# A change to a kernel

A Trainium2 kernel in Tile for eight cores. Each change is traced through the code before it is run; then its result is given, and at the end why.

## The inputs

From the reference program:

~~~python
D_MODEL = 1024
BATCH = 1
SEQ = 1024
DEPTH = 1
CONV_W = D_MODEL
CONV_K = 3
M_HEADS = 8
M_V = D_MODEL
M_DV = M_V // M_HEADS
M_DK = M_DV // 2
M_QK = M_HEADS * M_DK
QK_CONV_K = 4
CHUNK = 64
P_HEADS = 8
N_KEYS = 128
N_EXPERTS = N_KEYS * N_KEYS
P_TOPK = 16
P_DQ = 256
P_DKH = P_DQ // 2
P_BLOCK = 128
EPS = 1e-6
_IN_SIZES = (CONV_W, CONV_W, CONV_W, M_QK, M_QK, M_V, M_V, M_HEADS, M_HEADS, D_MODEL, D_MODEL)
IN_WIDTH = sum(_IN_SIZES)
SPLIT_IDX = tuple(int(s) for s in np.cumsum(_IN_SIZES)[:-1])
kernel_name = "hybrid_conv_mlstm_peer_block"
_drawn_inputs = setup_float32
def setup_float32(seed: int = 0) -> dict:
    key = jax.random.key(0)
    ks = jax.random.split(key, 24)
    L, D = DEPTH, D_MODEL
    def nrm(k, shape, scale):
        return jax.random.normal(k, shape, jnp.float32) * scale
    return {
        "x": nrm(ks[0], (BATCH, SEQ, D), 1.0),
        "c": nrm(ks[1], (BATCH, D), 1.0),
        "w_ada": nrm(ks[2], (L, D, 6 * D), 0.2 * D ** -0.5),
        "b_ada": nrm(ks[3], (L, 6 * D), 0.02),
        "norm1_pre": 1.0 + nrm(ks[4], (L, D), 0.05),
        "norm1_post": 1.0 + nrm(ks[5], (L, D), 0.05),
        "w_in": nrm(ks[6], (L, D, IN_WIDTH), D ** -0.5),
        "conv_a_w": nrm(ks[7], (L, CONV_K, CONV_W), CONV_K ** -0.5),
        "conv_qk_w": nrm(ks[8], (L, QK_CONV_K, 2 * M_QK), QK_CONV_K ** -0.5),
        "b_igate": nrm(ks[9], (L, M_HEADS), 0.1),
        "b_fgate": jnp.linspace(3.0, 6.0, M_HEADS, dtype=jnp.float32)[None, :] + nrm(ks[10], (L, M_HEADS), 0.1),
        "mh_norm_w": 1.0 + nrm(ks[11], (L, M_V), 0.05),
        "w_branch_a": nrm(ks[12], (L, CONV_W, D), CONV_W ** -0.5),
        "w_branch_m": nrm(ks[13], (L, M_V, D), M_V ** -0.5),
        "w_out": nrm(ks[14], (L, D, D), D ** -0.5),
        "norm2_pre": 1.0 + nrm(ks[15], (L, D), 0.05),
        "norm2_post": 1.0 + nrm(ks[16], (L, D), 0.05),
        "peer_wq": nrm(ks[17], (L, D, P_HEADS * P_DQ), D ** -0.5),
        "peer_subkeys": nrm(ks[18], (L, P_HEADS, 2, N_KEYS, P_DKH), P_DKH ** -0.5),
        "peer_u": nrm(ks[19], (L, N_EXPERTS, D), D ** -0.5),
        "peer_v": nrm(ks[20], (L, N_EXPERTS, D), D ** -0.5),
    }
def setup_float32(seed=0):
    import zlib
    import numpy as np
    out = dict(_drawn_inputs(seed))
    spreads = {}
    factors = {'norm1_pre': 3.208,
     'norm1_post': 4.194,
     'b_igate': 200.0,
     'mh_norm_w': 7.074,
     'norm2_post': 8.0}
    for name, (base, spread) in spreads.items():
        noise = np.random.default_rng([zlib.crc32(name.encode()), seed]).standard_normal(out[name].shape)
        drawn = base * np.exp(spread * noise) if base else spread * noise
        out[name] = __import__('jax').numpy.asarray(drawn.astype(out[name].dtype))
    for name, factor in factors.items():
        out[name] = (out[name] * factor).astype(out[name].dtype)
    return out
def setup_inputs():
    return {k: jnp.asarray(v).astype(jnp.bfloat16) for k, v in setup_float32(0).items()}
~~~

## The kernel

This version passes the check below. Parts that the changes do not touch are left out, as marked.

~~~python
import math
import concourse.bass as bass
import concourse.tile as tile
from concourse import mybir
from concourse.kernels.custom_comms.mesh import tile_mesh_allgather_device, tile_mesh_alltoall_device
AL = mybir.AluOpType
AF = mybir.ActivationFunctionType
F32 = mybir.dt.float32
F32R = mybir.dt.float32r
F16 = mybir.dt.float16
BF = mybir.dt.bfloat16
I32 = mybir.dt.int32
AX = mybir.AxisListType
RG = [list(range(8))]
KB = 1024
EPS = 1e-6
LN32 = math.log(32.0)
CORES = ("core_a", "core_b", "hbm")
def input_shard_spec():
    return {
        "peer_u": (None, CORES, None),
        "peer_v": (None, CORES, None),
        "w_ada": (None, CORES, None),
    }
def dbg(name, ap):
    pass
def kernel(tc, ins, outs):
    nc = tc.nc
    pid = nc.partition_id()
    V, S, G, PE = nc.vector, nc.scalar, nc.gpsimd, nc.tensor
    with tc.sbuf_pool(name="big", bufs=1) as big, tc.psum_pool(name="ps", bufs=4) as ps:
        uid = [0]
        def T(shape, dtype, off, name):
            return big.tile(shape, dtype, name=name, offset=int(off))
        def PB(tag, dtype=F32, width=None):
            uid[0] += 1
            return ps.tile([128, width or (2048 // mybir.dt.size(dtype))], dtype, name=f"ps{uid[0]}", tag=tag)
        HIT = [(T([128, 8, n, 128], F16, 2 * k0 * KB, f"HI{k0}"), k0) for k0, n in ((0, 2), (2, 2), (4, 4))]
        LOT = [(T([128, 8, 4, 128], F16, (16 + 2 * k0) * KB, f"LO{k0}"), k0) for k0 in (0, 4)]
        def kt_of(tiles, k):
            t_, k0 = [p for p in tiles if p[1] <= k][-1]
            return t_[:, :, k - k0, :]
        WADA = T([128, 16, 128], BF, 64 * KB, "WADA")
        WADB = T([128, 32, 128], BF, 56 * KB, "WADB")
        WA = T([128, 8, 1024], BF, 80 * KB, "WA")
        WM = T([128, 8, 1024], BF, 96 * KB, "WM")
        WO = T([128, 8, 1024], BF, 112 * KB, "WO")
        WIN = T([128, 8, 1040], BF, 128 * KB, "WIN")
        SMALL = 176.5 * KB
        cur = [SMALL]
        def A(shape, dtype, name):
            n = 1
            for s in shape[1:]:
                n *= s
            b = (n * mybir.dt.size(dtype) + 31) // 32 * 32
            t = T(shape, dtype, cur[0], name)
            cur[0] += b
            assert cur[0] <= 207.5 * KB, (name, cur[0] / KB)
            return t
        p1 = [144.5 * KB]
        def P1(shape, dtype, name):
            n = 1
            for s in shape[1:]:
                n *= s
            b = (n * mybir.dt.size(dtype) + 31) // 32 * 32
            t = T(shape, dtype, p1[0], name)
            p1[0] += b
            assert p1[0] <= SMALL, (name, p1[0] / KB)
            return t
# ... lines 70 to 76 left out
        XO = T([128, 1024], BF, 76 * KB, "XO")
        cb = A([128, 1], BF, "cb")
        WIF = A([128, 8, 16], BF, "WIF")
        gb = A([128, 2], BF, "gb")
        wada_r = ins["w_ada"][0].rearrange("p (j n) -> p j n", n=128)
        def ld(**kw):
            return tc.keep_in_program_order(nc.sync.dma_start(**kw))
        def queue_behind(ins_, other):
            tc.add_manual_dep(ins_.ins, other.ins.name,
                              mybir.DependencyInfo(mybir.DependencyClass.NoSync, mybir.DependencyReason.DATA),
                              reason="issue order")
        def lnexp():
            return tc.keep_in_program_order(S.preload_act_table_set("natural_log_exp_and_others"))
        ld(out=cb[:], in_=ins["c"][:, bass.ds(pid * 128, 128)].rearrange("o p -> p o"))
        ld(out=XO[:], in_=ins["x"][0][bass.ds(pid * 128, 128), :])
        ld(out=WADA[:], in_=wada_r[:, 0:16, :])
        ld(out=rows[56:64, :], in_=vec("norm1_pre", 128))
        ld(out=rows[8:56, :], in_=vec("b_ada", 128))
        wr = ins["w_in"][0].rearrange("(k p) n -> p k n", p=128)
        def win(dst, src, w):
            ld(out=WIN[:, :, dst : dst + w], in_=wr[:, :, bass.ds(src, w)])
        def after(dst, src):
            return V.tensor_copy(dst, src)
        win(0, pid * 64 + 3072, 64)
        win(64, pid * 64 + 3584, 64)
        wsq = lambda n: ins[n][0].rearrange("(k p) n -> p k n", p=128)
        identf = A([128, 128], F32, "identf")
        G.memset(identf[:], 1.0)
        G.affine_select(out=identf[:], in_=identf[:], pattern=[[-1, 128]], base=0, channel_multiplier=1,
                        compare_op=AL.is_equal, fill=0.0)
        onesf = A([128, 128], F32, "onesf")
        G.memset(onesf[:], 1.0)
        triuf = A([128, 128], F32, "triuf")
        triu_c = G.affine_select(out=triuf[:], in_=onesf[:], pattern=[[1, 128]], base=0, channel_multiplier=-1,
                        compare_op=AL.is_ge, fill=0.0)
        queue_behind(G.dma_start(out=rows2[91:95, 0:64], in_=ins["conv_qk_w"][0][:, bass.ds(pid * 64, 64)]), triu_c)
        queue_behind(G.dma_start(out=rows2[91:95, 64:128], in_=ins["conv_qk_w"][0][:, bass.ds(pid * 64 + 512, 64)]), triu_c)
        queue_behind(G.dma_start(out=rows2[88:91, :], in_=ins["conv_a_w"][0][:, bass.ds(pid * 128, 128)]), triu_c)
        queue_behind(G.dma_start(out=gb[:, 0:1], in_=ins["b_igate"][:, bass.ds(pid, 1)].to_broadcast([128, 1])), triu_c)
        queue_behind(G.dma_start(out=gb[:, 1:2], in_=ins["b_fgate"][:, bass.ds(pid, 1)].to_broadcast([128, 1])), triu_c)
        identb = A([128, 128], BF, "identb")
        cst_b = V.tensor_copy(identb[:], identf[:])
        identh = A([128, 128], F16, "identh")
        cst_h = V.tensor_copy(identh[:], identf[:])
        triuh = A([128, 128], F16, "triuh")
        V.tensor_copy(triuh[:], triuf[:])
        onesh = A([128, 128], F16, "onesh")
        V.memset(onesh[:], 1.0)
        onesr = A([128, 128], F32R, "onesr")
# ... lines 126 to 135 left out
        eps_c, leps_c, lhalf_c, one_c = (cst[:, j : j + 1] for j in range(4))
        S.preload_act_table_set("natural_log_exp_and_others")
        cc_ = A([128, 1], F32, "cc_")
        cpc = V.tensor_copy(cc_[:], cb[:])
        queue_behind(cpc, cst_b)
        queue_behind(cpc, cst_h)
        se = A([128, 1], F32, "se")
        se_exp = S.activation(out=se[:], in_=cc_[:], func=AF.Exp, scale=-1.0)
        V.tensor_scalar(out=se[:], in0=se[:], scalar1=1.0, scalar2=None, op0=AL.add)
        V.reciprocal(se[:], se[:])
        V.tensor_mul(out=se[:], in0=se[:], in1=cc_[:])
        sil = A([128, 2], F16, "sil")
        V.tensor_copy(sil[:, 0:1], se[:])
        V.tensor_tensor(out=sil[:, 1:2], in0=se[:], in1=sil[:, 0:1], op=AL.subtract)
        def ada_part(W, n, name, stream=None):
            pa = PB("a")
            for j in range(n):
                PE.matmul(pa[:, 2 * j : 2 * j + 2], lhsT=W[:, j, :], rhs=sil[:], start=True, stop=True)
            mine = A([128, n], F32, name + "m")
            red = V.tensor_reduce(out=mine[:], in_=pa[:, 0 : 2 * n].rearrange("p (j two) -> p j two", two=2), axis=AX.X, op=AL.add)
            every = A([128, 8, n], F32, name + "e")
            tile_mesh_allgather_device(tc, every[:], mine[:], "R p f -> S p R f", replica_groups=RG, stream=stream)
            out = A([128, n], F32, name)
            return (mine, red), out, lambda: V.tensor_reduce(out=out[:], in_=every[:].rearrange("p r n -> p n r"), axis=AX.X, op=AL.add)
        (ada1m, ada1_red), ada1, ada1_sum = ada_part(WADA, 16, "ada1")
        after(WIN[0:1, 0, 128:129], ada1m[0:1, 0:1])
        win(128, pid * 128 + 4096, 128)
        ld(out=WIF[:], in_=wr[:, :, 6144:6160])
        ada1_sum()
        sqj = T([128, 1024], BF, 78 * KB, "sqj")
        ssx = A([128, 1], F32, "ssx")
        rsx = A([128, 1], F32, "rsx")
        queue_behind(S.activation(out=sqj[:], in_=XO[:], func=AF.Square, accum_out=ssx[:]), se_exp)
        S.activation(out=rsx[:], in_=ssx[:], func=AF.Ln, scale=1.0 / 1024, bias=eps_c)
        S.activation(out=rsx[:], in_=rsx[:], func=AF.Exp, scale=-0.5)
        dg = A([128, 128], F32, "dg")
        dgi = V.tensor_scalar(out=dg[:], in0=identf[:], scalar1=rsx[:, 0:1], scalar2=None, op0=AL.mult)
        queue_behind(ada1_red, dgi)
        pr = PB("a")
        PE.matmul(pr[:, 0:128], lhsT=onesf[:], rhs=dg[:], start=True, stop=True)
        rst = A([128, 128], F32, "rst")
        S.copy(rst[:], pr[:, 0:128])
        pxo = PB("b", BF)
        for k in range(8):
            PE.transpose(pxo[:, k * 128 : (k + 1) * 128], XO[:, k * 128 : (k + 1) * 128], identb[:])
        xn = T([128, 8, 128], F32, 80 * KB, "xn")
        V.tensor_tensor(out=xn[:], in0=pxo[:].rearrange("p (a b) -> p a b", a=8), in1=rst[:].unsqueeze(1).to_broadcast([128, 8, 128]), op=AL.mult)
        xoT = A([128, 8, 128], BF, "xoT")
        pt = PB("a", BF)
# ... lines 185 to 194 left out
        tmpa = A([128, 8], F32, "tmpa")
        V.tensor_tensor(out=B1, in0=ada1[:, 0:8], in1=cols[:, 8:16], op=AL.add)
        V.tensor_tensor(out=tmpa[:], in0=ada1[:, 8:16], in1=cols[:, 16:24], op=AL.add)
        V.scalar_tensor_tensor(out=A1, in0=tmpa[:], scalar=1.0, in1=cols[:, 56:64], op0=AL.add, op1=AL.mult)
        h32 = T([128, 8, 128], F32, 84 * KB, "h32")
        HL = [T([128, n, 128], F16, (88 + k0 / 4) * KB, f"HL{k0}") for k0, n in ((0, 2), (2, 2), (4, 4))]
        hl = lambda k: HL[min(k // 2, 2)][:, k if k < 2 else k - 2 if k < 4 else k - 4, :]
        HL2 = [T([128, 4, 128], F16, (124 + j) * KB, f"HL2{j}") for j in range(2)]
        def affine(eng, out, k):
            if eng is S:
                S.activation(out=out, in_=xn[:, k, :], func=AF.Identity, scale=A1[:, k : k + 1], bias=B1[:, k : k + 1])
            else:
                return eng.tensor_scalar(out=out, in0=xn[:, k, :], scalar1=A1[:, k : k + 1], scalar2=B1[:, k : k + 1],
                                         op0=AL.mult, op1=AL.add)
        last_h32 = None
        for k in range(8):
            r_ = affine(S if k in (1, 3, 6) else V, hl(k), k)
        gate = after(WIN[0:1, 0, 272:273], HL[2][0:1, 0, 0:1])
        win(272, pid * 128 + 5120, 128)
        for k in range(8):
            r_ = affine(S if k in (2, 5, 7) else V, h32[:, k, :], k)
            if k not in (2, 5, 7):
                queue_behind(r_, gate)
                last_h32 = r_
        tc.keep_in_program_order(S.copy(xoT[:], pxo[:].rearrange("p (a b) -> p a b", a=8)))
        pidv = V.partition_id()
        for j in range(2):
            wif = V.tensor_copy(WIN[:, :, 256 + j : 257 + j], WIF[:, :, bass.ds(pidv + 8 * j, 1)])
            queue_behind(wif, last_h32)
        for src, k0 in zip(HL, (0, 2, 4)):
            n = 4 if k0 == 4 else 2
            V.tensor_tensor(out=HL2[k0 // 4][:, k0 % 4 : k0 % 4 + n, :], in0=h32[:, k0 : k0 + n, :], in1=src[:], op=AL.subtract)
        flat = lambda t: t[:].rearrange("p r k t -> p r (k t)")
        gath = [(flat(dst), src[:].rearrange("p k t -> p (k t)")) for src, (dst, _) in zip(HL + HL2, HIT + LOT)]
        with tc.collective(replica_groups=RG, shared_outs=[o for o, _ in gath], sems=5) as cc:
            incs = [cc.remote_dma_broadcast_einops(o, i_, remote_sem=cc.sems[n], repeat="R p f -> S p R f")
                    for n, (o, i_) in enumerate(gath)]
            for n, (o, _) in enumerate(gath):
                cc.wait_inc(cc.sems[n], incs[n], acquire=[o])
        def half(dst, name, n, src=None):
            for j in range(n):
                w = 8 // n
                if src is not None:
                    after(dst[0:1, j * w, 0:1], src)
                ld(out=dst[:, j * w : (j + 1) * w, :], in_=wsq(name)[:, j * w : (j + 1) * w, :])
        after(WIN[0:1, 0, 656:657], HL2[1][0:1, 0, 0:1])
        for dst, src in ((656, pid * 128), (784, pid * 128 + 2048), (912, pid * 128 + 1024)):
            win(dst, src, 128)
        HF = T([128, 8, 8, 128], F32R, 80 * KB, "HF")
        WF = T([128, 3, 8, 128], F32R, 112 * KB, "WF")
        def proj(col, w, fine, tag, hook=None):
            res = [PB(tag), PB(tag)]
            for k in range(8) if fine is None else (0, 1, 4, 5, 2, 6, 3, 7):
                for hh in range(2):
                    r_ = slice(4 * hh, 4 * hh + 4)
                    if fine is None:
                        l_, m_ = WIN[:, k, col : col + w], kt_of(HIT, k)[:, r_, :]
                    else:
                        l_, m_ = WF[:, fine, k, :], HF[:, r_, k, :]
                    mm = PE.matmul(res[hh][0:w, :], lhsT=l_, rhs=m_, start=(k == 0), stop=(k == 7))
                    if fine == 0:
                        queue_behind(mm, ab_mm)
                if hook is not None and k == 1:
                    hook()
            return res
        off_uq = p1[0]
        uq = P1([128, 1040], F16, "uq")
        V.memset(uq[:, 0:3], 0.0)
        vt = P1([128, 8, 128], F16, "vt")
        ifs = A([128, 8, 2], F32, "ifs")
        pqk = [PB("a") for _ in range(2)]
        pv = [PB("b") for _ in range(4)]
        for ks in ((0, 1), (2, 3), (4, 5, 6, 7)):
            for k in ks:
                for hh in range(2):
                    tc.keep_in_program_order(PE.matmul(pqk[hh][:], lhsT=WIN[:, k, 0:128], rhs=kt_of(HIT, k)[:, 4 * hh : 4 * hh + 4, :],
                                                       start=(k == 0), stop=(k == 7)))
            for g in range(4):
                for j in range(2):
                    for k in ks:
                        tc.keep_in_program_order(PE.matmul(pv[g][:, j * 130 : j * 130 + 130], lhsT=kt_of(HIT, k)[:, g * 2 + j, :],
                                                           rhs=WIN[:, k, 128:258], start=(k == 0 and j == 0),
                                                           stop=(k == 7 and j == 1)))
            if ks[0] == 2:
                pt2 = PB("a", BF)
                PE.transpose(pt2[:, 0:128], rows2[:], identb[:])
                cols2 = A([128, 96], F32, "cols2")
                cols2_c = V.tensor_copy(cols2[:], pt2[:, 0:96])
        dq = [T([128, 128], BF, 46 * KB + 256 * j, f"dq{j}") for j in range(4)]
        for j in range(4):
            G.tensor_tensor(out=dq[j][:], in0=identf[:], in1=cols2[:, 91 + j : 92 + j].to_broadcast([128, 128]), op=AL.mult)
        w64 = A([128, 3], F32, "w64")
        G.tensor_scalar(out=w64[:], in0=cols2[:, 88:91], scalar1=1.0 / 64, scalar2=None, op0=AL.mult)
        dw = [T([128, 128], F32R, 47 * KB + 512 * j, f"dw{j}") for j in range(3)]
        for j in range(3):
            G.tensor_tensor(out=dw[j][:], in0=identf[:], in1=w64[:, j : j + 1].to_broadcast([128, 128]), op=AL.mult)
        for hh in range(2):
            S.copy(uq[:, 3 + hh * 512 : 3 + (hh + 1) * 512], pqk[hh][:])
        for g in range(4):
            pvv = pv[g][:, 0:260].rearrange("p (j c) -> p j c", j=2)
            S.copy(vt[:, 2 * g : 2 * g + 2, :], pvv[:, :, 0:128])
            V.tensor_copy(ifs[:, 2 * g : 2 * g + 2, :], pvv[:, :, 128:130])
        gbf = A([128, 2], F32, "gbf")
        queue_behind(V.tensor_copy(gbf[:], gb[:]), cols2_c)
        gt = A([128, 8, 8], F32, "gt")
        ip, fp, t0, t1, lf, lx, acl = (gt[:, j, :] for j in range(7))
        V.tensor_copy(ip, ifs[:, :, 0])
        V.tensor_copy(fp, ifs[:, :, 1])
        V.tensor_scalar(out=ip, in0=ip, scalar1=gbf[:, 0:1], scalar2=None, op0=AL.add)
        V.tensor_scalar(out=fp, in0=fp, scalar1=gbf[:, 1:2], scalar2=None, op0=AL.add)
        S.activation(out=t0, in_=fp, func=AF.Abs)
        S.activation(out=t0, in_=t0, func=AF.Exp, scale=-1.0)
        gate_ln = S.activation(out=t0, in_=t0, func=AF.Ln, bias=one_c)
        V.tensor_scalar(out=t1, in0=fp, scalar1=0.0, scalar2=None, op0=AL.min)
        V.tensor_tensor(out=lf, in0=t1, in1=t0, op=AL.subtract)
        V.tensor_tensor_scan(out=lx, data0=lf, data1=lf, initial=0.0, op0=AL.add, op1=AL.bypass)
        tho = P1([128, 1024], F16, "tho")
        dbg("lf", lf)
        V.tensor_tensor(out=lx, in0=lx, in1=lf, op=AL.subtract)
        po_ = [PB("a"), PB("a")]
        def o_mm(ks):
            for k in ks:
                for hh in range(2):
                    tc.keep_in_program_order(PE.matmul(po_[hh][:], lhsT=WIN[:, k, 272:400], rhs=kt_of(HIT, k)[:, 4 * hh : 4 * hh + 4, :],
                                                       start=(k == 0), stop=(k == 7)))
        o_mm(range(5))
        pB = PB("a")
        tc.keep_in_program_order(PE.matmul(pB[:, 0:8], lhsT=triuf[:], rhs=lf, start=True, stop=False))
        tc.keep_in_program_order(PE.matmul(pB[:, 0:8], lhsT=onesf[:], rhs=lx, start=False, stop=True))
        o_mm(range(5, 8))
        for hh in range(2):
            queue_behind(S.activation(out=tho[:, hh * 512 : (hh + 1) * 512], in_=po_[hh][:], func=AF.Tanh, scale=0.5), gate_ln)
        AB = A([128, 16], F32, "AB")
        ac = AB[:, 0:8]
        V.tensor_copy(AB[:, 8:16], pB[:, 0:8])
        V.tensor_tensor(out=ac, in0=ip, in1=pB[:, 0:8], op=AL.subtract)
        acl_i = V.tensor_scalar(out=acl, in0=ac, scalar1=-LN32, scalar2=None, op0=AL.add)
        MR = P1([128, 1024], F32, "MR")
        mR = P1([128, 1024], F32, "mR")
        pAB = PB("a")
        ab_mm = tc.keep_in_program_order(PE.matmul(pAB[0:16, 0:128], lhsT=AB[:], rhs=identf[:], start=True, stop=True))
        ABr = A([16, 128], F32, "ABr")
        abr_i = V.tensor_copy(ABr[:], pAB[0:16, 0:128])
        queue_behind(abr_i, acl_i)
        wfc = queue_behind(S.copy(WF[:, 0, :, :], WIN[:, :, 656:784]), gate_ln)
        queue_behind(S.copy(WF[:, 1, :, :], WIN[:, :, 784:912]), gate_ln)
        for k in range(8):
            hf_i = (G if k < 4 else V).tensor_tensor(out=HF[:, :, k, :], in0=kt_of(HIT, k), in1=kt_of(LOT, k), op=AL.add)
            if k >= 4:
                queue_behind(hf_i, abr_i)
        queue_behind(V.tensor_copy(WF[:, 2, :, :], WIN[:, :, 912:1040]), hf_i)
        ABd = tc.dram_tile([16, 128], F32, name="ABd")
        ld(out=ABd, in_=ABr[:])
        for j, dst in enumerate((MR, mR)):
            ld(out=dst[:], in_=ABd[8 * j : 8 * j + 8, :].rearrange("(o a) b -> o (a b)", o=1).to_broadcast([128, 1024]))
        ld(out=WADB[:], in_=wada_r[:, 16:48, :])
        ld(out=rows3[0:8, :], in_=vec("norm1_post", 128))
        ld(out=rows3[8:16, :], in_=vec("norm2_pre", 128))
        ld(out=rows3[16:24, :], in_=vec("norm2_post", 128))
        ld(out=rows3[24:25, :], in_=ins["mh_norm_w"][:, bass.ds(pid * 128, 128)])
        for dst, src in ((400, pid * 128 + 7184), (528, pid * 128 + 6160)):
            win(dst, src, 128)
        scan_i = V.tensor_tensor_scan(out=MR[:], data0=MR[:], data1=zc[:].to_broadcast([128, 1024]), initial=0.0, op0=AL.max, op1=AL.max)
        queue_behind(scan_i, hf_i)
        dbg("MR", MR[:])
        qkc = P1([128, 1024], F16, "qk_")
        kt = P1([64, 1024], F16, "k_")
        qk = [qkc[0:64, :], kt[:]]
        th = P1([128, 512], F16, "th")
        for hh in range(2):
            pc = PB("b")
            for j in range(4):
                tc.keep_in_program_order(PE.matmul(pc[:], lhsT=dq[j][:], rhs=uq[:, hh * 512 + j : hh * 512 + j + 512], start=(j == 0), stop=(j == 3)))
            S.activation(out=th[:], in_=pc[:], func=AF.Tanh, scale=0.5)
            queue_behind(V.scalar_tensor_tensor(out=qkc[:, hh * 512 : (hh + 1) * 512], in0=th[:], scalar=1.0, in1=pc[:], op0=AL.add, op1=AL.mult), hf_i)
        ld(out=kt[:], in_=qkc[64:128, :])
        UN = [T([128, 4, 1024], BF, (64 + 8 * (j % 2)) * KB, f"UN{j}") for j in range(4)]
        ur = ins["peer_u"][0].rearrange("(b p) d -> p b d", p=128)
        for j in range(2):
            ld(out=UN[j][:], in_=ur[:, 4 * j : 4 * j + 4, :])
        half(WA, "w_branch_a", 2)
        half(WM, "w_branch_m", 2)
        half(WO, "w_out", 2)
        pass
        pass
        Wt = P1([128, 36 * 128], F16, "Wt")
        md = P1([128, 128], F32, "md")
        WO_ = [i * 8 * 128 - 128 * (i * (i - 1) // 2) for i in range(8)]
        for i in range(8):
            b, o = i * 128, WO_[i]
            V.tensor_scalar(out=md[:], in0=MR[:, b : b + 128], scalar1=ac[:, i : i + 1], scalar2=None, op0=AL.max)
            S.activation(out=Wt[:, o : o + 128], in_=md[:], func=AF.Exp, scale=-1.0, bias=acl[:, i : i + 1])
            if i < 7:
                S.activation(out=Wt[:, o + 128 : o + 1024 - b], in_=MR[:, b + 128 :], func=AF.Exp, scale=-1.0, bias=acl[:, i : i + 1])
            last_wt = V.tensor_tensor(out=Wt[:, o : o + 128], in0=Wt[:, o : o + 128], in1=triuh[:], op=AL.mult)
        queue_behind(V.tensor_tensor(out=mR[:], in0=mR[:], in1=MR[:], op=AL.add), last_wt)
        for hh in range(2):
            sl = slice(hh * 512, (hh + 1) * 512)
            S.activation(out=mR[:, sl], in_=mR[:, sl], func=AF.Exp, scale=-2.0, bias=leps_c)
        pt3_ = PB("a", BF)
        PE.transpose(pt3_[:, 0:128], rows3[:], identb[:])
        cols3 = A([128, 25], F32, "cols3")
        V.tensor_copy(cols3[:], pt3_[:, 0:25])
        _, ada2, ada2_sum = ada_part(WADB, 32, "ada2", "o")
        c32 = T([128, 1024], F32, 32 * KB, "c32")
        up = T([128, 1032], F32R, 36 * KB, "up")
        cv = T([128, 1024], F32, 41 * KB, "cv")
        off_ya = cur[0]
        YA = A([128, 8, 128], F16, "YA")
        V.tensor_copy(up[:, 0:2], zc[:].to_broadcast([128, 2]))
        for hh, pp in enumerate(proj(656, 128, 0, "b")):
            S.copy(c32[:, hh * 512 : (hh + 1) * 512], pp[:])
        for hh, pp in enumerate(proj(784, 128, 1, "b")):
            V.tensor_tensor(out=up[:, 2 + hh * 512 : 2 + (hh + 1) * 512], in0=pp[:], in1=c32[:, hh * 512 : (hh + 1) * 512],
                            op=AL.mult)
        pbb = proj(912, 128, 2, "b")
        for hh in range(2):
            pcv = PB("a")
            for j in range(3):
                PE.matmul(pcv[:], lhsT=dw[j][:], rhs=up[:, hh * 512 + j : hh * 512 + j + 512], start=(j == 0), stop=(j == 2))
            S.copy(cv[:, hh * 512 : (hh + 1) * 512], pcv[:])
        num, den = [], []
        Pt = [T([128, 512], F16, off_uq + j * KB, f"Pt{j}") for j in range(2)] + [P1([128, 512], F16, f"Pt{j}") for j in range(2, 4)]
        n_ = 0
        for hh in range(2):
            num.append(PB("b"))
            den.append(PB("b"))
            for i in range(4 * hh + 4):
                P = Pt[n_ % 4]
                n_ += 1
                b = i * 128
                lo = max(b, hh * 512)
                w = (hh + 1) * 512 - lo
                o = lo - hh * 512
                wo = WO_[i] + lo - b
                psc = PB("a")
                PE.matmul(psc[:, 0:w], lhsT=qk[1][:, b : b + 128], rhs=qk[0][:, lo : lo + w], start=True, stop=True)
                V.tensor_tensor(out=P[:, 0:w], in0=psc[:, 0:w], in1=Wt[:, wo : wo + w], op=AL.mult)
                st, sp = i == 0, i == 4 * hh + 3
                PE.matmul(num[hh][:, o:512], lhsT=vt[:, i, :], rhs=P[:, 0:w], start=st, stop=sp)
                PE.matmul(den[hh][:, o:512], lhsT=onesh[:], rhs=P[:, 0:w], start=st, stop=sp)
            if hh == 0:
                for h2_, pp in enumerate(pbb):
                    V.tensor_tensor(out=YA[:, 4 * h2_ : 4 * h2_ + 4, :], in0=pp[:].rearrange("p (s t) -> p s t", s=4),
                                    in1=cv[:, h2_ * 512 : (h2_ + 1) * 512].rearrange("p (s t) -> p s t", s=4), op=AL.mult)
                YAR = A([128, 8, 128], F16, "YAR")
                tile_mesh_alltoall_device(tc, YAR[:], YA[:], replica_groups=RG)
        nt = [T([128, 512], F32, (16 + 2 * j) * KB, f"nt{j}") for j in range(2)]
        lse = lnexp()
        off_ym = cur[0]
        YM = A([128, 8, 128], F16, "YM")
        last_ym = None
        def norm(hh):
            nonlocal last_ym
            sl = slice(hh * 512, (hh + 1) * 512)
            sq = T([128, 512], F32R, 20 * KB, f"sq{hh}")
            e1 = T([128, 512], F32, 22 * KB, f"e1{hh}")
            fl = T([128, 512], F32, (24 + 2 * hh) * KB, f"fl{hh}")
            S.activation(out=sq[:], in_=num[hh][:], func=AF.Square, scale=128.0 ** -0.5)
            S.activation(out=e1[:], in_=den[hh][:], func=AF.Square, scale=EPS ** 0.5)
            pq = PB("a")
            tc.keep_in_program_order(PE.matmul(pq[:], lhsT=onesr[:], rhs=sq[:], start=True, stop=True))
            V.scalar_tensor_tensor(out=fl[:], in0=mR[:, sl], scalar=1e19, in1=e1[:], op0=AL.min, op1=AL.max)
            V.scalar_tensor_tensor(out=fl[:], in0=pq[:], scalar=1e-18, in1=fl[:], op0=AL.add, op1=AL.add)
            queue_behind(S.activation(out=fl[:], in_=fl[:], func=AF.Ln), lse)
            S.activation(out=fl[:], in_=fl[:], func=AF.Exp, scale=-0.5)
            V.tensor_tensor(out=nt[hh][:], in0=num[hh][:], in1=fl[:], op=AL.mult)
            V.scalar_tensor_tensor(out=nt[hh][:], in0=tho[:, sl], scalar=1.0, in1=nt[hh][:], op0=AL.add, op1=AL.mult)
            last_ym = V.tensor_scalar(out=YM[:, 4 * hh : 4 * hh + 4, :], in0=nt[hh][:].rearrange("p (s t) -> p s t", s=4),
                            scalar1=cols3[:, 24:25], scalar2=0.5, op0=AL.mult, op1=AL.mult)
        norm(0)
        res_ga = proj(528, 128, None, "a", lambda: norm(1))
        YMR = A([128, 8, 128], F16, "YMR")
        tile_mesh_alltoall_device(tc, YMR[:], YM[:], replica_groups=RG)
        adb = A([128, 4, 8], F32, "adb")
        queue_behind(ada2_sum(), last_ym)
        V.tensor_tensor(out=adb[:].rearrange("p j r -> p (j r)"), in0=ada2[:], in1=cols[:, 24:56], op=AL.add)
        V.tensor_tensor(out=G1, in0=adb[:, 0, :], in1=cols3[:, 0:8], op=AL.mult)
        V.tensor_copy(B2, adb[:, 1, :])
        V.scalar_tensor_tensor(out=A2, in0=adb[:, 2, :], scalar=1.0, in1=cols3[:, 8:16], op0=AL.add, op1=AL.mult)
        V.tensor_tensor(out=G2, in0=adb[:, 3, :], in1=cols3[:, 16:24], op=AL.mult)
        YG = T([128, 8, 2, 128], F16, 28 * KB, "YG")
        YGR = A([128, 8, 2, 128], F16, "YGR")
        for kind, col in ((0, 528), (1, 400)):
            for hh, pp in enumerate(proj(col, 128, None, "a") if kind else res_ga):
                S.activation(out=YG[:, 4 * hh : 4 * hh + 4, kind, :], in_=pp[:].rearrange("p (s t) -> p s t", s=4),
                             func=AF.Tanh, scale=0.5)
        tile_mesh_alltoall_device(tc, YGR[:].rearrange("p s c t -> p s (c t)"), YG[:].rearrange("p s c t -> p s (c t)"),
                                  replica_groups=RG)
        U = T([128, 8, 2048], BF, 32 * KB, "U")
        def u_part(j, behind=None):
            for blk in range(4 * j, 4 * j + 4):
                pu = PB("b" if j == 3 else "a", BF)
                for k in range(8):
                    t_ = PE.transpose(pu[:, k * 128 : (k + 1) * 128], UN[j][:, blk % 4, k * 128 : (k + 1) * 128], identb[:])
                    if behind is not None and k == 0:
                        queue_behind(t_, behind)
                on_act = blk in (8, 9, 10, 12) if behind is not None else blk % 2
                eng = S.copy if on_act else V.tensor_copy
                cp = eng(U[:, :, blk * 128 : (blk + 1) * 128], pu[:].rearrange("p (k e) -> p k e", k=8))
                if behind is not None:
                    queue_behind(cp, last_rs if on_act else last_h2)
        SKN = T([128, 16, 128], BF, 160 * KB, "SKN")
        ld(out=SKN[:], in_=ins["peer_subkeys"][0].rearrange("h c n d -> n (h c) d"))
        for j in range(2):
            u_part(j)
            ld(out=UN[j + 2][:], in_=ur[:, 4 * j + 8 : 4 * j + 12, :])
        WQ = T([128, 8, 2048], BF, 0, "WQ")
        half(WQ, "peer_wq", 4, YGR[0:1, 0, 0, 0:1])
        q4 = 128 * KB
        MH = T([128, 8, 128], F16, q4, "MH")
        mt = [T([128, 512], F32, q4 + 4 * KB + 2 * KB * j, f"mt{j}") for j in range(4)]
        pAs, pMs = [PB("b") for _ in range(2)], [PB("b") for _ in range(2)]
        for pps, Wt_, src in ((pAs, WA, YAR), (pMs, WM, YMR)):
            for cc in range(8):
                for k in range(8):
                    PE.matmul(pps[cc // 4][:, (cc % 4) * 128 : (cc % 4 + 1) * 128], lhsT=Wt_[:, k, cc * 128 : (cc + 1) * 128],
                              rhs=src[:, k, :], start=(k == 0), stop=(k == 7))
        r4 = lambda t: t[:].rearrange("p (s t) -> p s t", s=4)
        for hh in range(2):
            sl = slice(4 * hh, 4 * hh + 4)
            V.scalar_tensor_tensor(out=r4(mt[hh]), in0=YGR[:, sl, 0, :], scalar=1.0, in1=r4(pAs[hh]), op0=AL.add, op1=AL.mult)
        for hh in range(2):
            sl = slice(4 * hh, 4 * hh + 4)
            tc.keep_in_program_order(V.scalar_tensor_tensor(out=r4(mt[2 + hh]), in0=YGR[:, sl, 1, :], scalar=1.0, in1=r4(pMs[hh]), op0=AL.add, op1=AL.mult))
            tc.keep_in_program_order(V.scalar_tensor_tensor(out=MH[:, sl, :], in0=r4(mt[hh]), scalar=64.0, in1=r4(mt[2 + hh]), op0=AL.mult, op1=AL.add))
        py = [PB("a") for _ in range(2)]
        for kh in range(2):
# ... lines 523 to 530 left out
        h2 = T([128, 8, 128], F32, q4 + 24 * KB, "h2")
        H2 = T([128, 8, 128], F16, q4 + 28 * KB, "H2")
        x1T = A([128, 8, 128], F32, "x1T")
        HS = [slice(4 * hh, 4 * hh + 4) for hh in range(2)]
        v4_ = lambda t: t[:].rearrange("p (s t) -> p s t", s=4)
        gb4 = lambda g, sl: g[:, sl].unsqueeze(2).to_broadcast([128, 4, 128])
        rb4 = lambda: rst[:].unsqueeze(1).to_broadcast([128, 4, 128])
        lnexp()
        def rms(sq, scale, bias):
            pss = PB("b")
            for k in range(8):
                PE.matmul(pss[:, 0:128], lhsT=onesb[:], rhs=sq[:, k, :], start=(k == 0), stop=(k == 7))
            tc.keep_in_program_order(S.activation(out=rst[:], in_=pss[:, 0:128], func=AF.Ln, scale=scale, bias=eps_c))
            return tc.keep_in_program_order(S.activation(out=rst[:], in_=rst[:], func=AF.Exp, scale=-0.5, bias=bias))
        for hh in range(2):
            S.activation(out=sqy[:, HS[hh], :], in_=v4_(py[hh]), func=AF.Square)
        for hh in range(2):
            V.tensor_tensor(out=yw[:, HS[hh], :], in0=v4_(py[hh]), in1=gb4(G1, HS[hh]), op=AL.mult)
        first_rs = rms(sqy, 0.25 / 1024, lhalf_c)
        for sl in HS:
            tc.keep_in_program_order(V.tensor_tensor(out=yw[:, sl, :], in0=yw[:, sl, :], in1=rb4(), op=AL.mult))
            last_x1 = tc.keep_in_program_order(V.tensor_tensor(out=x1T[:, sl, :], in0=yw[:, sl, :], in1=xoT[:, sl, :], op=AL.add))
            S.activation(out=sqz[:, sl, :], in_=x1T[:, sl, :], func=AF.Square)
        for sl in HS:
            queue_behind(V.tensor_tensor(out=yw[:, sl, :], in0=x1T[:, sl, :], in1=gb4(A2, sl), op=AL.mult), last_x1)
        last_rs = rms(sqz, 1.0 / 1024, zc[:])
        for sl in HS:
            V.tensor_tensor(out=h2[:, sl, :], in0=yw[:, sl, :], in1=rb4(), op=AL.mult)
            last_h2 = V.tensor_tensor(out=H2[:, sl, :], in0=h2[:, sl, :], in1=gb4(B2, sl), op=AL.add)
        skT = T([128, 16, 128], BF, 172 * KB, "skT")
        for g in range(2):
            pk = PB("a", BF)
            for j in range(8):
                t_ = PE.transpose(pk[:, j * 128 : (j + 1) * 128], SKN[:, g * 8 + j, :], identb[:])
                if j == 0:
                    queue_behind(t_, last_wo)
            queue_behind(S.copy(skT[:, g * 8 : g * 8 + 8, :], pk[:].rearrange("p (a b) -> p a b", a=8)), (first_rs, last_rs)[g])
        for j in range(2, 4):
            u_part(j, last_wo)
        HA = T([128, 8, 8, 128], F16, 64 * KB, "HA")
        tile_mesh_allgather_device(tc, HA[:].rearrange("p r k t -> p r (k t)"), H2[:].rearrange("p k t -> p (k t)"),
                                   "R p f -> S p R f", replica_groups=RG)
        VV = T([128, 16, 1024], BF, 80 * KB, "VV")
        vr = ins["peer_v"][0].rearrange("(b p) d -> p b d", p=128)
        for j in range(4):
            after(VV[0:1, 4 * j, 0:1], HA[0:1, 0, 0, 0:1])
            ld(out=VV[:, 4 * j : 4 * j + 4, :], in_=vr[:, 4 * j : 4 * j + 4, :])
        qh = T([128, 2, 16, 128], F16, 120 * KB, "qh")
        sc = T([128, 16, 128], I32, 112 * KB, "sc")
        iot = A([128, 128], I32, "iot")
        G.iota(iot[:], pattern=[[1, 128]], base=0, channel_multiplier=0)
        def queries(g):
            pq = PB("a")
            for j in range(4):
                m = g * 4 + j
                for k in range(8):
                    PE.matmul(pq[:, j * 128 : (j + 1) * 128], lhsT=WQ[:, k, m * 128 : (m + 1) * 128], rhs=H2[:, k, :],
                              start=(k == 0), stop=(k == 7))
            r4 = pq[:].rearrange("p (s t) -> p s t", s=4)
            S.copy(qh[:, 0, 4 * g : 4 * g + 4, :], r4)
            V.tensor_tensor(out=qh[:, 1, 4 * g : 4 * g + 4, :], in0=r4, in1=qh[:, 0, 4 * g : 4 * g + 4, :], op=AL.subtract)
        def scores(g):
            pS = PB("a")
            for j in range(4):
                m = g * 4 + j
                for s_ in range(2):
                    PE.matmul(pS[:, j * 128 : (j + 1) * 128], lhsT=qh[:, s_, m, :], rhs=skT[:, m, :], start=(s_ == 0),
                              stop=(s_ == 1))
            V.scalar_tensor_tensor(out=sc[:, 4 * g : 4 * g + 4, :], in0=pS[:].bitcast(I32).rearrange("p (a b) -> p a b", a=4),
                                   scalar=-128, in1=iot[:].unsqueeze(1).to_broadcast([128, 4, 128]), op0=AL.bitwise_and,
                                   op1=AL.bitwise_or)
        queries(0)
# ... lines 603 to 608 left out
        def K(shape, dtype, name):
            n = 1
            for s in shape[1:]:
                n *= s
            t = T(shape, dtype, tk[0], name)
            tk[0] += (n * mybir.dt.size(dtype) + 31) // 32 * 32
            assert tk[0] <= 32 * KB, name
            return t
        NEG = -3.0e38
# ... lines 618 to 625 left out
        code = K([128, 50], I32, "code")
        pos = 0
        for a0, a1, nb in ((0, 1, 16), (1, 2, 8), (2, 3, 5), (3, 4, 4), (4, 5, 3), (5, 8, 2), (8, 16, 1)):
            na = a1 - a0
            o = cand[:, :, pos : pos + na * nb].rearrange("p h (a b) -> p h a b", a=na)
            V.tensor_tensor(out=o, in0=v4[:, :, 0, a0:a1].unsqueeze(3).to_broadcast([128, 8, na, nb]),
                            in1=v4[:, :, 1, 0:nb].unsqueeze(2).to_broadcast([128, 8, na, nb]), op=AL.add)
            G.iota(code[:, pos : pos + na * nb].rearrange("p (a b) -> p a b", a=na), pattern=[[16, na], [1, nb]], base=16 * a0,
# ... lines 634 to 636 left out
        V.scalar_tensor_tensor(out=ci, in0=ci, scalar=-256, in1=code[:].unsqueeze(1).to_broadcast([128, 8, 50]),
                               op0=AL.bitwise_and, op1=AL.bitwise_or)
# ... lines 639 to 645 left out
        V.tensor_tensor(out=ge[:], in0=s16[:], in1=s16[:, :, 0:1].to_broadcast([128, 8, 16]), op=AL.subtract)
        S.activation(out=ge[:], in_=ge[:], func=AF.Exp)
        gs = K([128, 8], F32, "gs")
        V.tensor_reduce(out=gs[:], in_=ge[:], axis=AX.X, op=AL.add)
        V.reciprocal(gs[:], gs[:])
        EG = K([128, 3, 128], BF, "EG")
        V.tensor_tensor(out=EG[:, 2, :].rearrange("p (h k) -> p h k", h=8), in0=ge[:],
                        in1=gs[:].unsqueeze(2).to_broadcast([128, 8, 16]), op=AL.mult)
        rk = K([128, 2, 8, 16], I32, "rk")
        si = s16[:].bitcast(I32)
        V.tensor_scalar(out=rk[:, 0, :, :], in0=si, scalar1=0xF0, scalar2=4, op0=AL.bitwise_and, op1=AL.arith_shift_right)
        V.tensor_scalar(out=rk[:, 1, :, :], in0=si, scalar1=0xF, scalar2=None, op0=AL.bitwise_and)
# ... lines 658 to 660 left out
        V.tensor_scalar(out=ki[:], in0=v16[:].bitcast(I32), scalar1=127, scalar2=None, op0=AL.bitwise_and)
# ... lines 662 to 677 left out
        EGT = A([128, 3, 128], BF, "EGT")
        V.tensor_copy(EGT[:], pt3[:, 0:384].rearrange("p (a b) -> p a b", a=3))
        GZ = T([128, 16, 4, 8, 32], BF, 128 * KB, "GZ")
        GS = [T([128, 8, 16, 32], BF, (16 + 8 * j) * KB, f"GS{j}") for j in range(2)]
        GR = [T([128, 8, 16, 32], BF, 8 * (j % 2) * KB, f"GR{j}") for j in range(4)]
        OA = T([128, 128, 64], BF, 112 * KB, "OA")
        OB = T([128, 128, 64], BF, 160 * KB, "OB")
        def zphase(half):
            for blk in range(16):
                pz = PB("b")
                for k in range(8):
                    rhs = HA[:, :, k, half * 64 : half * 64 + 64].rearrange("p r (c t) -> p c r t", c=2)
                    PE.matmul(pz[:], lhsT=U[:, k, blk * 128 : (blk + 1) * 128], rhs=rhs, start=(k == 0), stop=(k == 7))
                S.activation(out=GZ[:, blk, 2 * half : 2 * half + 2, :, :].rearrange("p c r t -> p (c r t)"), in_=pz[:],
                             func=AF.Gelu_apprx_tanh)
        tab = T([128, 16, 64], BF, off_ym, "tab")
        EJ = T([128, 2, 8, 64], BF, off_ya, "EJ")
# ... lines 695 to 697 left out
        def gates(half):
            E = EGT[:, :, half * 64 : half * 64 + 64]
# ... lines 700 to 723 left out
        def gmul(half):
            for c2 in range(2):
                ch = half * 2 + c2
                g_ = GZ[:, :, ch, :, :]
                V.tensor_tensor(out=g_, in0=g_, in1=GR[ch][:].rearrange("p r n t -> p n r t"), op=AL.mult)
        fin = {}
        def vphase(t0, t1, j):
            nt_ = t1 - t0
            YS = T([128, 8, 8, nt_], BF, (32 + 8 * (j % 2)) * KB, f"YS{j}")
            YR = T([128, 8, 8, nt_], BF, (48 + 8 * (j % 2)) * KB, f"YR{j}")
# ... lines 734 to 746 left out
        def finish(t0, t1, j):
# ... lines 748 to 752 left out
            YR = fin[j]
# ... lines 754 to 786 left out
            OT = T([np_, 8, dj * 128], BF, (64 + 8 * (j % 2)) * KB, f"OT{j}")
# ... lines 788 to 800 left out
~~~

## The check

Each version is built for the chip and then run in the instruction-level simulator with its race detector on. The run must end, and the outputs must be finite and agree with the reference within bounds. A version can fail by a data race, a semaphore race, a deadlock, NaN or inf, wrong values, a read of memory that it has not written, or a refusal by the build. The simulator fills memory that was never written with NaN and refuses most reads of bytes that still belong to an earlier tile. Tile gives a tile its slot at its first write; tiles of one tag take their slots in the order in which the code first writes them, while other ready work may be reordered; a deadlock over slots is found when the kernel is built.

## Change 1, to the kernel above

~~~diff
--- before.py
+++ after.py
@@ -238,7 +238,7 @@
                     after(dst[0:1, j * w, 0:1], src)
                 ld(out=dst[:, j * w : (j + 1) * w, :], in_=wsq(name)[:, j * w : (j + 1) * w, :])
         after(WIN[0:1, 0, 656:657], HL2[1][0:1, 0, 0:1])
-        for dst, src in ((656, pid * 128), (784, pid * 128 + 2048), (912, pid * 128 + 1024)):
+        for dst, src in ((656, pid * 128), (784, pid * 128 + 2048)):
             win(dst, src, 128)
         HF = T([128, 8, 8, 128], F32R, 80 * KB, "HF")
         WF = T([128, 3, 8, 128], F32R, 112 * KB, "WF")
@@ -287,7 +287,7 @@
         G.tensor_scalar(out=w64[:], in0=cols2[:, 88:91], scalar1=1.0 / 64, scalar2=None, op0=AL.mult)
         dw = [T([128, 128], F32R, 47 * KB + 512 * j, f"dw{j}") for j in range(3)]
         for j in range(3):
-            G.tensor_tensor(out=dw[j][:], in0=identf[:], in1=w64[:, j : j + 1].to_broadcast([128, 128]), op=AL.mult)
+            dw_i = G.tensor_tensor(out=dw[j][:], in0=identf[:], in1=w64[:, j : j + 1].to_broadcast([128, 128]), op=AL.mult)
         for hh in range(2):
             S.copy(uq[:, 3 + hh * 512 : 3 + (hh + 1) * 512], pqk[hh][:])
         for g in range(4):
@@ -305,6 +305,8 @@
         S.activation(out=t0, in_=fp, func=AF.Abs)
         S.activation(out=t0, in_=t0, func=AF.Exp, scale=-1.0)
         gate_ln = S.activation(out=t0, in_=t0, func=AF.Ln, bias=one_c)
+        tc.keep_in_program_order(gate_ln)
+        exp_set = tc.keep_in_program_order(S.preload_act_table_set("exp_and_others"))
         V.tensor_scalar(out=t1, in0=fp, scalar1=0.0, scalar2=None, op0=AL.min)
         V.tensor_tensor(out=lf, in0=t1, in1=t0, op=AL.subtract)
         V.tensor_tensor_scan(out=lx, data0=lf, data1=lf, initial=0.0, op0=AL.add, op1=AL.bypass)
@@ -322,8 +324,6 @@
         tc.keep_in_program_order(PE.matmul(pB[:, 0:8], lhsT=triuf[:], rhs=lf, start=True, stop=False))
         tc.keep_in_program_order(PE.matmul(pB[:, 0:8], lhsT=onesf[:], rhs=lx, start=False, stop=True))
         o_mm(range(5, 8))
-        for hh in range(2):
-            queue_behind(S.activation(out=tho[:, hh * 512 : (hh + 1) * 512], in_=po_[hh][:], func=AF.Tanh, scale=0.5), gate_ln)
         AB = A([128, 16], F32, "AB")
         ac = AB[:, 0:8]
         V.tensor_copy(AB[:, 8:16], pB[:, 0:8])
@@ -336,15 +336,17 @@
         ABr = A([16, 128], F32, "ABr")
         abr_i = V.tensor_copy(ABr[:], pAB[0:16, 0:128])
         queue_behind(abr_i, acl_i)
-        wfc = queue_behind(S.copy(WF[:, 0, :, :], WIN[:, :, 656:784]), gate_ln)
-        queue_behind(S.copy(WF[:, 1, :, :], WIN[:, :, 784:912]), gate_ln)
-        for k in range(8):
+        tc.keep_in_program_order(S.copy(WF[:, 0, :, :], WIN[:, :, 656:784]))
+        for hh in range(2):
+            tho_i = tc.keep_in_program_order(S.activation(out=tho[:, hh * 512 : (hh + 1) * 512], in_=po_[hh][:], func=AF.Tanh, scale=0.5))
+        wfx = S.copy(WF[:, 1, :, :], WIN[:, :, 784:912])
+        for k in (0, 1, 4, 5, 2, 6, 3, 7):
             hf_i = (G if k < 4 else V).tensor_tensor(out=HF[:, :, k, :], in0=kt_of(HIT, k), in1=kt_of(LOT, k), op=AL.add)
-            if k >= 4:
-                queue_behind(hf_i, abr_i)
-        queue_behind(V.tensor_copy(WF[:, 2, :, :], WIN[:, :, 912:1040]), hf_i)
+            queue_behind(hf_i, dw_i if k < 4 else acl_i if k == 4 else abr_i)
         ABd = tc.dram_tile([16, 128], F32, name="ABd")
         ld(out=ABd, in_=ABr[:])
+        win(912, pid * 128 + 1024, 128)
+        queue_behind(V.tensor_copy(WF[:, 2, :, :], WIN[:, :, 912:1040]), hf_i)
         for j, dst in enumerate((MR, mR)):
             ld(out=dst[:], in_=ABd[8 * j : 8 * j + 8, :].rearrange("(o a) b -> o (a b)", o=1).to_broadcast([128, 1024]))
         ld(out=WADB[:], in_=wada_r[:, 16:48, :])
@@ -357,17 +359,19 @@
         scan_i = V.tensor_tensor_scan(out=MR[:], data0=MR[:], data1=zc[:].to_broadcast([128, 1024]), initial=0.0, op0=AL.max, op1=AL.max)
         queue_behind(scan_i, hf_i)
         dbg("MR", MR[:])
-        qkc = P1([128, 1024], F16, "qk_")
+        qkc = P1([64, 1024], F16, "qk_")
         kt = P1([64, 1024], F16, "k_")
         qk = [qkc[0:64, :], kt[:]]
-        th = P1([128, 512], F16, "th")
-        for hh in range(2):
+        th = P1([128, 1024], F16, "th")
+        for hh in range(2):
+            sl = slice(hh * 512, (hh + 1) * 512)
             pc = PB("b")
             for j in range(4):
                 tc.keep_in_program_order(PE.matmul(pc[:], lhsT=dq[j][:], rhs=uq[:, hh * 512 + j : hh * 512 + j + 512], start=(j == 0), stop=(j == 3)))
-            S.activation(out=th[:], in_=pc[:], func=AF.Tanh, scale=0.5)
-            queue_behind(V.scalar_tensor_tensor(out=qkc[:, hh * 512 : (hh + 1) * 512], in0=th[:], scalar=1.0, in1=pc[:], op0=AL.add, op1=AL.mult), hf_i)
-        ld(out=kt[:], in_=qkc[64:128, :])
+            tc.keep_in_program_order(S.activation(out=th[:, sl], in_=pc[:], func=AF.Tanh, scale=0.5))
+            for dst, p in ((qkc, 0), (kt, 64)):
+                qk_i = V.scalar_tensor_tensor(out=dst[0:64, sl], in0=th[p : p + 64, sl], scalar=1.0, in1=pc[p : p + 64, :], op0=AL.add, op1=AL.mult)
+                queue_behind(qk_i, hf_i)
         UN = [T([128, 4, 1024], BF, (64 + 8 * (j % 2)) * KB, f"UN{j}") for j in range(4)]
         ur = ins["peer_u"][0].rearrange("(b p) d -> p b d", p=128)
         for j in range(2):
@@ -403,7 +407,7 @@
         YA = A([128, 8, 128], F16, "YA")
         V.tensor_copy(up[:, 0:2], zc[:].to_broadcast([128, 2]))
         for hh, pp in enumerate(proj(656, 128, 0, "b")):
-            S.copy(c32[:, hh * 512 : (hh + 1) * 512], pp[:])
+            tc.keep_in_program_order(S.copy(c32[:, hh * 512 : (hh + 1) * 512], pp[:]))
         for hh, pp in enumerate(proj(784, 128, 1, "b")):
             V.tensor_tensor(out=up[:, 2 + hh * 512 : 2 + (hh + 1) * 512], in0=pp[:], in1=c32[:, hh * 512 : (hh + 1) * 512],
                             op=AL.mult)
@@ -438,6 +442,7 @@
                     V.tensor_tensor(out=YA[:, 4 * h2_ : 4 * h2_ + 4, :], in0=pp[:].rearrange("p (s t) -> p s t", s=4),
                                     in1=cv[:, h2_ * 512 : (h2_ + 1) * 512].rearrange("p (s t) -> p s t", s=4), op=AL.mult)
                 YAR = A([128, 8, 128], F16, "YAR")
+                after(YAR[0:1, 0, 0:1], HF[0:1, 0, 7, 0:1])
                 tile_mesh_alltoall_device(tc, YAR[:], YA[:], replica_groups=RG)
         nt = [T([128, 512], F32, (16 + 2 * j) * KB, f"nt{j}") for j in range(2)]
         lse = lnexp()
~~~

### Trace

1. The diff, in order.
- `win(912, ...)` leaves the loop and is issued after the `ABd` store; it fills `WIN[:, :, 912:1040]`.
- `dw_i` names the last G `dw` product.
- `gate_ln` is kept in order and followed by a preload of `exp_and_others`.
- The `tho` Tanh pair moves after the `WF` slot 0 copy, so `po_` (tag "a") lives longer.
- The `HF` loop runs 0,1,4,5,2,6,3,7 with new queue edges. The `WF` slot 2 copy follows the new `win`.
- `qkc` becomes [64,1024], `th` becomes [128,1024], and `kt` is written by V instead of DMA.
- The `c32` copies are kept in order.
- A V copy from `HF` into `YAR[0:1, 0, 0:1]` precedes the alltoall.

2. Does `WF[:, 2]` read columns 912..1039 before they are filled? `win(912, pid * 128 + 1024, 128)` is written just above `V.tensor_copy(WF[:, 2, :, :], WIN[:, :, 912:1040])`, so Tile sees a RAW pair and emits the wait. Source and width equal the old ones. Nothing between the old and new places reads those columns. The line closes it.

3. Can moving the load make a cycle? On sync the order is `ABd` store, `win(912)`, the `MR` and `mR` loads. The store needs `ABr`, which needs `pAB`, which needs `AB`, which needs `pB`, `lf` and `t0`. None of these needs column 912. V waits for `win(912)` in the slot 2 copy; `abr_i` comes before it, since the copy is behind `hf_i` (k=7), and k=7 is behind `abr_i`. So V has issued what the store needs before it waits for the load. No cycle.

4. Loop edges. First trip k=0 on G: behind `dw_i`, also G. Trip k=4 on V: behind `acl_i`, V. Trips 5, 6 and 7: behind `abr_i`, V. G trips 2 and 3: `dw_i`. Last trip k=7 is on V, so `hf_i` is still a V instruction for `scan_i` and the others. All edges point backward in the code. `proj` visits the same order with start at 0 and stop at 7, and each of its reads has its own data dependency on all eight k.

5. Tag "a", four slots. First writes in order: pqk0, pqk1, pt2, po0, po1, pB, pAB, then pt3_. po1, pB and pAB need the slots of pqk0, pqk1 and pt2, freed by the `uq` copies and `cols2_c`. While `po_` is held, po0, po1, pB and pAB fill exactly four slots. Does anything before `tho` need a fifth? `pc` uses "b"; `pt3_` is the next "a", and can take pB's slot after `ac` is formed. `tho` itself waits for `S.copy(WF[:, 0...])`, which needs `win(656)`, gated only by `HL2`. No slot cycle.

6. ScalarE kept instructions from `gate_ln` to `lse`, in code order: `gate_ln`, preload, WF0 copy, tho0, tho1, th0, th1, the two c32 copies, `lse`. th0 needs `pc`, made from `uq` and `dq`, with `pc` slots freed by the `pv` evacuations. These S copies are not kept, and the data of `gate_ln` already needs `ifs` from those banks. c32 needs WF0 and `HF`; `lse` needs nothing. Each item depends on earlier work only. WF1 loses its edge to `gate_ln`, but its data edge from `win(784)` remains.

7. Tables. After the preload the functions are Copy, Tanh and Exp. The Trainium skill's ScalarE page lists exp and tanh in `exp_and_others`. The Ln of `norm` is behind `lse`, which reloads the log set. The earlier Ln for `rsx` feeds the `dg` and `xn` chain, hence precedes `gate_ln` by data. Closed.

8. The q/k writes. For hh=0, p=0: `th[0:64, 0:512]` and `pc[0:64, :]` into `qkc[0:64, 0:512]`. For p=64: `th[64:128, 0:512]` and `pc[64:128, :]` into `kt[0:64, 0:512]`. hh=1 repeats this with 512:1024. All 64x1024 elements of both tiles are written before the score matmuls. Is the shift legal? in0 is SBUF and in1 is PSUM, both starting at 64: a single PSUM tensor input, within the PSUM page's rule, and never two SBUF tensors in different quadrants. The output starts at partition 0, 64 lanes long, quadrant-aligned; the VectorE page's `held()` treats an output start in another quadrant as a delay, not a refusal. `win(0, ...)` holds q and `win(64, ...)` holds k, so the halves match the removed DMA's `qkc[64:128, :]`. ScalarE's read of `pc` ends before V's, because V needs `th`: no bank collision.

9. Space in P1, in bytes: uq 2080, vt 2048, tho 2048, MR 4096, mR 4096, qkc 2048, kt 2048, th 2048, Wt 9216, md 512, Pt2 and Pt3 2048. Sum 32288. Start 147968, end 180256; limit 176.5 KB = 180736. So 480 bytes remain, 1024 fewer than before. The definitions of `rows`, `rows2` and `rows3` are among left-out lines 70 to 76; if those used P1 the sum would grow. That cannot be decided from the print; the printed allocations fit.

10. `after(YAR[0:1, 0, 0:1], HF[0:1, 0, 7, 0:1])`. The shapes are [1,1] on both sides, F32R to F16 in SBUF. `HF` k=7 was written by V. Is `HF` still alive? `WA` (80 KB) and `WM` (96 KB) overlap `HF` (80 to 112 KB), and their loads stand earlier in the code. Tile's release of a tile depends on all its accessors, so the `WA` load now also waits for this V copy.

11. Does that close a cycle? Sync stops at `half(WA, ...)` until the copy runs. The V work before the copy uses `Wt`, `psc`, `pbb`, `cv` and `up`; its inputs come from `MR`, `mR`, `WADB`, `rows3`, the `WIN` columns and `UN`, all loaded on sync before `half(WA)`. The copy itself needs only `HF`, and `YAR` has fresh space from `A`. No dependency runs from the copy to a later sync load. Closed by the order of the `ld` calls.

12. Could a peer's alltoall write land before the local copy, leaving a wrong element? `YAR` is passed as the collective's output after the copy, so the copy is an earlier access of the same tile; peers wait for the ready signal, which must follow earlier accesses. The exchange then overwrites all eight slots, that element included. The helper's body is not printed, but reused outputs such as `HA` rest on the same ordering.

13. Weighing. No fault follows from the printed lines. The riskiest new access is the `HF` read late in the attention loop, which delays `WA`; it is closed because the copy needs no load behind `half(WA, ...)`. The remaining doubts are the 480-byte margin with lines 70 to 76 unseen, and the ready signal. The forecast is a pass.

Verdict before the run: it passes the check (chance of passing: 80 in 100).

### Result

The version passed the check.

## Why change 1 passed

A near version read memory that it had not written, or went out of bounds:

~~~text
concourse.bass_interp.WorkerFailure: Worker process crashed during simulation: 4 (exit code 1), 8 (exit code 1)
Worker 4 raised RuntimeError: Attempt to read data for sbuf tensor WIN_117 (id: 16) accessed memory that's uninitialized
(The other workers' errors are in this exception's `raised`, and on stderr.)
~~~

From that version to this one:

~~~diff
--- before.py
+++ after.py
@@ -344,8 +344,8 @@
             hf_i = (G if k < 4 else V).tensor_tensor(out=HF[:, :, k, :], in0=kt_of(HIT, k), in1=kt_of(LOT, k), op=AL.add)
             queue_behind(hf_i, dw_i if k < 4 else acl_i if k == 4 else abr_i)
-        queue_behind(V.tensor_copy(WF[:, 2, :, :], WIN[:, :, 912:1040]), hf_i)
         ABd = tc.dram_tile([16, 128], F32, name="ABd")
         ld(out=ABd, in_=ABr[:])
         win(912, pid * 128 + 1024, 128)
+        queue_behind(V.tensor_copy(WF[:, 2, :, :], WIN[:, :, 912:1040]), hf_i)
         for j, dst in enumerate((MR, mR)):
             ld(out=dst[:], in_=ABd[8 * j : 8 * j + 8, :].rearrange("(o a) b -> o (a b)", o=1).to_broadcast([128, 1024]))
~~~

The easiest place to break is the moved load of `WIN[:, :, 912:1040]`. Change 1 takes 912 out of the early `win` loop and issues `win(912, pid * 128 + 1024, 128)` only after `ld(out=ABd, in_=ABr[:])`. The reader of those columns is `V.tensor_copy(WF[:, 2, :, :], WIN[:, :, 912:1040])`. In this version it is written after the load, so it depends on it and Tile makes it wait.

In the near version the same copy stood above `ABd`, ahead of the `win(912, ...)` call. Tile tracks dependencies in the order the code traces them, so an earlier read can gain no wait on a later write. Its `hf_i` edge orders it behind the `HF` sum, not behind the load. The message says that a read of `WIN_117` touched uninitialized memory. It does not name the columns, but the two versions differ only in that copy's place, and the copy reads only 912:1040 of `WIN`, so those are the bytes.

The rule comes from the code order together with Tile's tracing of read-after-write. The move also keeps the queue free of a cycle: `ABr` needs nothing from column 912, and `abr_i` precedes the copy through `hf_i`. What the near version would return on a chip is not run.

The trace in hindsight. The forecast was right. Step 2 decided it: it checked that the load stands above the copy, the difference the near run exposes. Step 13 instead ranked the `HF` read as riskiest and called it late in the attention loop, though it stands in the `if hh == 0` branch, after four of the twelve inner trips. The diff from the near version does not touch that read, and the message concerns `WIN`.

Step 11 is false in one item: V work before the copy does not take inputs from "`WIN` columns and `UN`" as far as `UN` goes. `UN` is first read in `u_part`, written after the `YAR` copy. Its conclusion stands. Step 4 overstates one item: each matmul of `proj` that reads `HF` reads one k slice, `HF[:, r_, k, :]`, so it needs the sum of that k and not of all eight; the order it checks is right all the same.

Step 9 recounts correctly: 32288 bytes, 480 left; the pass settles the doubt over the left-out lines. Step 12 rested on an unprinted helper, a guess; the pass settles that it raised no fault in the simulator.

To carry over. When a load is moved later in a Tile kernel, find every read that touches any of those columns and check that it is written after the load. A queue edge to some other instruction does not supply the missing data dependency.
